# A change to a kernel

A Trainium2 kernel in raw Bass. Each change is traced through the code before it is run; then its result is given, and at the end why.

## The inputs

From the reference program:

~~~python
D_MODEL = 1024
BATCH = 1
SEQ = 512
DEPTH = 2
CHUNK = 64
QBLOCK = 128
N_A = DEPTH // 2
N_B = DEPTH - N_A
FOX_HEADS = 16
FOX_HEAD_DIM = 64
FOX_WIDTH = FOX_HEADS * FOX_HEAD_DIM
MLA_HEADS = 16
MLA_NOPE = 128
MLA_ROPE = 64
MLA_V = 128
KV_LORA = 256
Q_LORA = 768
ROPE_THETA = 10000.0
D_FF = 2816
CONV_W = 3
EPS = 1e-6
N_EVEN = (DEPTH + 1) // 2
N_ODD = DEPTH // 2
NSA_HEADS = 8
HEAD_DIM = 64
KV_GROUPS = 2
HEADS_PER_GROUP = NSA_HEADS // KV_GROUPS
N_BRANCH = 3
CMP_BLOCK = 32
CMP_STRIDE = 16
CMP_HIDDEN = 128
SEL_BLOCK = 64
SEL_TOPK = 8
WINDOW = 512
Q_BLOCK = 128
FORCE_BONUS = 1e4
NEG = -1e30
POOL_WIDTH = D_MODEL // 2
POOL_WINDOWS = (2, 4, 8, 16)
POOL_GROUPS = len(POOL_WINDOWS)
POOL_GROUP_DIM = POOL_WIDTH // POOL_GROUPS
NSA_WIDTH = NSA_HEADS * HEAD_DIM
KV_WIDTH = KV_GROUPS * HEAD_DIM
GATE_WIDTH = NSA_HEADS * N_BRANCH
IN_WIDTH = NSA_WIDTH + N_BRANCH * 2 * KV_WIDTH + GATE_WIDTH + POOL_WIDTH
MIX_WIDTH = NSA_WIDTH + POOL_WIDTH
CONV_WIDTH = 31
def setup_inputs(seed=0):
    out = dict(first_inputs(seed))
    for name, value in second_inputs(seed + 1).items():
        if name != "x":
            out[name + "_2"] = value
    return out
def setup_inputs(seed=0):
    import zlib
    import numpy as np
    out = dict(_drawn_inputs(seed))
    spreads = {}
    factors = {'fox_norm': 8.0,
     'kv_in_norm': 8.0,
     'kv_norm': 8.0,
     'mla_norm': 8.0,
     'q_norm': 8.0,
     'ffn_norm': 4.072,
     'ffn_conv_b': 8.0,
     'cmp_pos_k_2': 22.455,
     'conv_b_pw1_2': 5.916,
     'conv_b_dw_2': 3.107,
     'conv_ln_b_2': 6.224,
     'conv_b_pw2_2': 3.853}
    for name, (base, spread) in spreads.items():
        noise = np.random.default_rng([zlib.crc32(name.encode()), seed]).standard_normal(out[name].shape)
        drawn = base * np.exp(spread * noise) if base else spread * noise
        out[name] = __import__('jax').numpy.asarray(drawn.astype(out[name].dtype))
    for name, factor in factors.items():
        out[name] = (out[name] * factor).astype(out[name].dtype)
    return out
~~~

## The kernel

This version passes the check below. Parts that the changes do not touch are left out, as marked.

~~~python
from contextlib import ExitStack
import numpy as np
import concourse.bass as bass
from concourse import mybir
F = mybir.dt.float32
R = mybir.dt.float32r
ALU = mybir.AluOpType
ACT = mybir.ActivationFunctionType
AX = mybir.AxisListType.X
P = 128
T = 512
TT = T // P
D = 1024
KD = D // P
SLAB = KD * P
RAW = 2
RING = 4
HID = 2816
KH = HID // P
FOX_H, DH = 16, 64
FOX_PAIRS = FOX_H // 2
MLA_H, NOPE, ROPE, LAT, QLAT = 16, 128, 64, 256, 768
KL, KQ = LAT // P, QLAT // P
NSA_H = 8
CMP, STRIDE, SEL = 32, 16, 64
# ... lines 26 to 37 left out
SLAB_AT = {}
NSLABS = 0
for _name, _n in SLABS:
    SLAB_AT[_name] = NSLABS
# ... lines 42 to 44 left out
NCOLS = 0
# ... lines 46 to 56 left out
NSIDE = 512
NGATE = 3 * NSA_H
NCMPCOL = 32
NCMPTAB = NSA_H * TT * NCMPCOL
ALIBI_W = T + STRIDE
class Plan:
    def __init__(self):
        self.base, self.steps, self.reps, self.total = {}, {}, {}, 0
    def stage(self, name, steps, reps=1):
        assert name not in self.base and len(set(steps)) == len(steps), name
        self.base[name], self.steps[name], self.reps[name] = self.total, list(steps), reps
        self.total += len(steps) * reps
    def after(self, name, step, turn=0):
        return turn * len(self.steps[name]) + (self.base[name] + self.steps[name].index(step) + 1)
    def before(self, name):
        return self.base[name]
    def end(self, name):
        return self.base[name] + len(self.steps[name]) * self.reps[name]
# ... lines 75 to 83 left out
    return [f"sc{h}b1", f"sc{h}b0", f"sc{h}b2"]
def max_vec(h):
# ... lines 86 to 92 stand in the diff
        act.stage(name + ".stat", ["root"] + (["root_cols"] if cols else []))
        vec.stage(name + ".stat", ["rstd"] + (["rstd_cols"] if cols else []))
# ... lines 95 to 102 left out
    def glu_in(name, conv):
        pe.stage(name, [], KH // 2)
        a = ["tapg", "tapv", "silu", "hi"] if conv else ["silu", "hi"]
        v = ["ug", "uv", "c1g", "c1v", "c2g", "c2v", "mul", "lo"] if conv else ["ug", "uv", "mul", "lo"]
# ... lines 107 to 122 stand in the diff
    v_max = max_vec(0) + max_vec(1)
    v_norm = ["rc0", "on0", "rc1", "on1", "olo"]
    pe_max = attn_pe(0) + attn_pe(1)
    pe_sc = score_pe(0) + score_pe(1)
# ... lines 127 to 133 stand in the diff
    for name, reps, two in (("fox_loop", 3, twice), ("fox_peel", 1, lambda s: [f"{x}.0" for x in s])):
        pe.stage(name, two(pe_body), reps)
# ... lines 136 to 140 left out
    vec.stage("fox_last", v_norm)
    out_layer("fox_out")
    norm_stats("ffn0")
# ... lines 144 to 151 stand in the diff
              "rstd_l", "ln0", "ln1", "lo_l0", "lo_l1"] + [f"{s}{j}" for j in range(KQ) for s in ("q", "q_lo")]
              + ["rstd_q", "cos_q", "sin_q"])
# ... lines 154 to 157 left out
    for half in "ab":
# ... lines 159 to 233 left out
    norm_stats("sw1")
    glu_in("sw1_in", False)
    out_layer("sw1_out", False)
# ... lines 237 to 250 stand in the diff
        w_lo = [sb(f"w_lo{n}", [P, SLAB], R) for n in range(RING)]
        rstd = sb("rstd", [P, T])
# ... lines 253 to 257 left out
        cols = sb("cols", [P, NCOLS])
        mats = sb("mats", [P, 3, P])
        ident = mats[:, 0, :]
# ... lines 261 to 264 left out
        side_raw = root
# ... lines 266 to 270 left out
        with ExitStack() as fox:
            o_hi = sb("fox_o_hi", [P, KD, T], R, fox)
            o_lo = sb("fox_o_lo", [P, KD, T], R, fox)
            fx = dict(
                v=sb("fox_v", [P, TT, D], F, fox),
                q_raw=sb("fox_q_raw", [P, T], F, fox), k_raw=sb("fox_k_raw", [P, T], F, fox),
# ... lines 277 to 285 left out
                negc=sb("fox_negc", [P, T], F, fox), negc_r=sb("fox_negc_r", [P, T], R, fox),
                negc_col=sb("fox_negc_col", [P, TT, FOX_H], F, fox),
# ... lines 288 to 296 left out
        with ExitStack() as mla:
            ml = dict(
# ... lines 299 to 302 left out
                q_raw=sb("mla_q_raw", [P, T], F, mla), rot=sb("mla_rot", [P, T], F, mla),
# ... lines 304 to 321 left out
        with ExitStack() as nsa:
            sb("nsa_under", [P, 2 * KD * T], F, nsa)
            ns = dict(
                o_hi=sb("nsa_o_hi", [P, KD, T], R, nsa), o_lo=sb("nsa_o_lo", [P, KD, T], R, nsa),
                q_raw=sb("nsa_q_raw", [P, NSA_H // 2, T], F, nsa),
                k_raw=sb("nsa_k_raw", [P, 2, 2, T], F, nsa),
# ... lines 328 to 337 left out
            ns.update(
                bk=sb("nsa_bk", [P, 2, T + STRIDE], F, misc), blk=sb("nsa_blk", [P, 16, 2, NCMPCOL], F, misc),
# ... lines 340 to 363 left out
        with ExitStack() as conf:
# ... lines 365 to 372 left out
                diag=[sb(f"conf_diag{c}", [P, PE_TAPS, P], F, conf) for c in range(2)],
# ... lines 374 to 380 stand in the diff
        slab_used = sem("slab_used")
        act_done = sem("act_done")
        vec_done = sem("vec_done")
        pool_done = sem("pool_done")
        pe_done = sem("pe_done")
        out_stored = sem("out_stored")
        tables_loaded = sem("tables_loaded")
        def kvq_slabs(t):
            return KD * (t + 1) // 6
# ... lines 390 to 410 stand in the diff
                    sp.dma_start(raw[n][:, :], stream[bass.ds(RAW * i + n, 1), :, :].rearrange("a p n -> (a p) n"))\
                        .then_inc(raw_loaded[n], 16)
            for n in range(0, KD, 2):
                sp.wait_ge(vec_done, V.after("final", f"y{n + 1}"))
                sp.dma_start(out_dram[:, n:n + 2, :], x[:, n:n + 2, :]).then_inc(out_stored, 16)
            sp.wait_ge(out_stored, 16 * KD // 2)
        @block.gpsimd
        def _(pool):
            order = [0]
            def own(plan_stage, step, turn=0):
                n = G.after(plan_stage, step, turn) - 1
                if isinstance(n, int) and n == 0:
                    return
                pool.wait_ge(pool_done, n)
            def zero_sum(name, read):
                own(name + ".zero", "zero")
                if read:
                    pool.wait_ge(pe_done, M.end(read + ".stat"))
# ... lines 429 to 553 left out
        def _(act):
            def own(plan_stage, step, turn=0):
                n = A.after(plan_stage, step, turn) - 1
                if isinstance(n, int) and n == 0:
                    return
                act.wait_ge(act_done, n)
            def split_hi(s0, turn=0, per=0):
                if isinstance(turn, int) and s0 + per * turn >= NSLABS:
                    return
                act.wait_ge(raw_loaded[s0 % RAW], 16 * (s0 // RAW + 1) + turn * (16 * per // RAW))
                if s0 >= RING:
                    act.wait_ge(slab_used, s0 - RING + 1 + turn * per)
                nc.scalar.activation(w_hi[s0 % RING][:, :], raw[s0 % RAW][:, :], ACT.Copy).then_inc(hi_ready, 1)
            def norm_unit(name, c, n, gain, turn=0, full=True, need=None):
                own(name, f"hi{c}" if full else f"sq{c}", turn)
                if need:
                    act.wait_ge(*need)
                if name != "x_in" or c >= 2:
                    act.wait_ge(pool_done, G.after(name, f"acc{c}", turn) - 2)
                if full:
                    nc.scalar.activation(h_hi[:, bass.ds(n, 1), :], x[:, bass.ds(n, 1), :], ACT.Copy,
                                         scale=col(gain, n)).then_inc(act_done, 1)
                nc.scalar.activation(sq[c % 2][:, :], x[:, bass.ds(n, 1), :], ACT.Square).then_inc(act_done, 1)
            def stats(name, width, cols_too=False):
                own(name + ".stat", "root")
                act.wait_ge(pe_done, M.after(name + ".stat", "sum"))
                nc.scalar.activation(root[:, :], bank[7][:, :], ACT.Sqrt, bias=col("eps"),
                                     scale=1.0 / width).then_inc(act_done, 1)
                if cols_too:
                    own(name + ".stat", "root_cols")
                    act.wait_ge(pe_done, M.after(name + ".stat", "cols"))
                    nc.scalar.activation(root_col[:, :], bank[6][:, 0:TT], ACT.Sqrt, bias=col("eps"),
                                         scale=1.0 / width).then_inc(act_done, 1)
            def out_layer(name, gain, full=True):
# ... lines 588 to 596 left out
                    half(1)
# ... lines 598 to 614 stand in the diff
            s = SLAB_AT["fox_v"]
# ... lines 616 to 625 left out
            act.wait_ge(vec_done, V.after("fox_v", "na"))
            nc.scalar.activation(fx["q_raw"][0:FOX_H, :], fx["na"][0:FOX_H, 0:T], ACT.Exp).then_inc(act_done, 1)
# ... lines 628 to 631 left out
            def fox_proj(name, sfx, turn, s0, per):
                split_hi(s0 + RING, turn, per)
                own(name, "qhi" + sfx, turn)
                act.wait_ge(vec_done, V.after(name, "qt" + sfx, turn))
                nc.scalar.activation(fx["q_hi"][:, :], fx["q_raw"][:, :], ACT.Copy).then_inc(act_done, 1)
                split_hi(s0 + 1 + RING, turn, per)
                for h in range(2):
                    own(name, f"khi{h}{sfx}", turn)
                    act.wait_ge(vec_done, V.after(name, "kt" + sfx, turn))
                    nc.scalar.activation(fx["k_hi"][h][h * DH:(h + 1) * DH, :], fx["k_raw"][h * DH:(h + 1) * DH, :],
                                         ACT.Copy).then_inc(act_done, 1)
            def fox_exps(name, sfx, turn, pair):
                for h in range(2):
                    for n, b, at in SCORE_TILES:
                        own(name, f"exp{h}t{n}{sfx}", turn)
                        act.wait_ge(pe_done, M.after(name, f"sc{h}b{b}{sfx}", turn))
                        w = (TT - n) * P
                        nc.scalar.activation(fx["prob"][h][:, PROB_AT[n]:PROB_AT[n] + w],
                                             bank[SLOT[h][b]][:, at:at + w], ACT.Exp,
                                             bias=fx["negc_col"][:, n, bass.ds(2 * pair + h, 1)]).then_inc(act_done, 1)
            def fox_out_hi(name, sfx, turn, pair):
                own(name, "ohi" + sfx, turn)
                act.wait_ge(vec_done, V.after(name, "on1" + sfx, turn))
# ... lines 655 to 661 stand in the diff
                    fox_proj("fox_loop", f".{c}", i, s + 2 + 2 * c, 4)
# ... lines 663 to 669 left out
            def glu_in(name, conv):
# ... lines 671 to 843 left out
            def nsa_group(i):
                name = "nsa_attn"
                def step(what, dst, src, *waits, **kw):
# ... lines 847 to 940 left out
        def _(dve):
            def own(plan_stage, step, turn=0):
                n = V.after(plan_stage, step, turn) - 1
                if isinstance(n, int) and n == 0:
                    return
                dve.wait_ge(vec_done, n)
            def split_lo(s0, turn=0, per=0):
                if isinstance(turn, int) and s0 + per * turn >= NSLABS:
                    return
                dve.wait_ge(hi_ready, s0 + 1 + turn * per)
                nc.vector.tensor_tensor(w_lo[s0 % RING][:, :], raw[s0 % RAW][:, :],
                                        w_hi[s0 % RING][:, :].bitcast(F), ALU.subtract).then_inc(lo_ready, 1)
            def norm_lo(name, c, n, gain, turn=0):
                own(name, f"lo{c}", turn)
                dve.wait_ge(act_done, A.after(name, f"hi{c}", turn))
                nc.vector.scalar_tensor_tensor(h_lo[:, bass.ds(n, 1), :], x[:, bass.ds(n, 1), :], col(gain, n),
                                               h_hi[:, bass.ds(n, 1), :].bitcast(F), ALU.mult, ALU.subtract)\
                    .then_inc(vec_done, 1)
            def stats(name, cols_too=False):
                own(name + ".stat", "rstd")
                dve.wait_ge(act_done, A.after(name + ".stat", "root"))
                nc.vector.reciprocal(rstd[:, :], root[:, :]).then_inc(vec_done, 1)
                if cols_too:
                    own(name + ".stat", "rstd_cols")
                    dve.wait_ge(act_done, A.after(name + ".stat", "root_cols"))
                    nc.vector.reciprocal(rstd_col[:, :], root_col[:, :]).then_inc(vec_done, 1)
            def out_layer(name, gain, full=True, bias=None):
# ... lines 968 to 987 left out
                    half(1)
# ... lines 989 to 1002 stand in the diff
                split_lo(s + c + RING)
            hs = slice(0, FOX_H)
            own("fox_v", "z0")
            dve.wait_ge(pe_done, M.after("fox_v", "f"))
            nc.vector.tensor_tensor(fx["z"][hs, :], rstd[hs, :], bank[4][hs, :], ALU.mult).then_inc(vec_done, 1)
# ... lines 1008 to 1011 left out
            nc.vector.scalar_tensor_tensor(fx["na"][hs, 0:T], fx["z"][hs, :], -1.0, fx["z"][hs, :], ALU.mult, ALU.min)\
                .then_inc(vec_done, 1)
            own("fox_v", "logf")
            dve.wait_ge(act_done, A.after("fox_v", "ln"))
            nc.vector.scalar_tensor_tensor(fx["na"][hs, 0:T], fx["z"][hs, :], 0.0, fx["k_raw"][hs, :], ALU.min,
                                           ALU.subtract).then_inc(vec_done, 1)
            own("fox_v", "scan")
            dve.wait_ge(pool_done, G.after("fox_v", "ones_row"))
            nc.vector.tensor_tensor_scan(fx["negc"][hs, :], fx["ones_row"][hs, :], fx["na"][hs, 0:T], 0.0, ALU.mult,
# ... lines 1021 to 1037 stand in the diff
                nc.vector.tensor_tensor(fx["q_lo"][:, :], fx["q_raw"][:, :], fx["q_hi"][:, :].bitcast(F),
                                        ALU.subtract).then_inc(vec_done, 1)
                for h in range(2):
                    own(name, f"sel{h}{sfx}", turn)
                    nc.vector.tensor_scalar(fx["sel"][h][:, :], ones[:, :], mats[:, 0, bass.ds(2 * pair + h, 1)], None,
                                            ALU.mult).then_inc(vec_done, 1)
# ... lines 1044 to 1060 stand in the diff
                nc.vector.tensor_tensor(
                    b["diag"][h][:, :, :], mats[:, 0:1, :].broadcast_to([P, TT, P]),
                    b["negm"][h][:, :].rearrange("p (t o) -> p t o", o=1).broadcast_to([P, TT, P]),
# ... lines 1064 to 1070 stand in the diff
                    sums = slice((1 - h) * DH, (2 - h) * DH)
                    own(name, f"rc{h}{sfx}", turn)
                    dve.wait_ge(pe_done, M.after(name, f"pv{h}{sfx}", turn))
                    nc.vector.reciprocal(fx["rec"][hs, :], bank[h][sums, :]).then_inc(vec_done, 1)
# ... lines 1075 to 1078 left out
                dve.wait_ge(act_done, A.after(name, "ohi" + sfx, turn))
                nc.vector.tensor_tensor(fox_o[1][:, bass.ds(pair, 1), :], fx["o"][:, :],
# ... lines 1081 to 1087 stand in the diff
                    fox_max("fox_loop", f".{c}", i)
                    fox_norm("fox_loop", f".{c}", i, 2 * i + c)
            fox_proj("fox_peel", ".0", 0, s + 14, 0, FOX_PAIRS - 1)
# ... lines 1091 to 1094 left out
            def glu_in(name, conv):
                if conv:
                    dve.wait_ge(pool_done, G.end("pad" + name[3]))
# ... lines 1098 to 1265 left out
                        nc.vector.tensor_tensor(ns["bk"][h * DH:(h + 1) * DH, g, 0:T - h],
                                                rstd[g * DH:(g + 1) * DH, h:T], bank[n][g * DH:(g + 1) * DH, h:T],
                                                ALU.mult).then_inc(vec_done, 1)
# ... lines 1269 to 1344 left out
                    nc.vector.scalar_tensor_tensor(ns["q_raw"][:, 2 * g + j, :], bank[4 * g + j][:, :], DH ** -0.5, rstd[:, :],
                                                   ALU.mult, ALU.mult).then_inc(vec_done, 1)
# ... lines 1347 to 1351 left out
                        nc.vector.tensor_tensor(ns["k_raw"][h * DH:(h + 1) * DH, g, b, :], rstd[b * DH:(b + 1) * DH, :],
                                                bank[4 * g + 2][b * DH:(b + 1) * DH, :], ALU.mult).then_inc(vec_done, 1)
# ... lines 1354 to 1496 left out
        def _(pe):
            def mm(out, lhs, rhs, start, stop):
                return nc.tensor.matmul(out, lhs, rhs, start=start, stop=stop)
# ... lines 1500 to 1507 left out
            def tile_of(name, out, s0, moving, parts=(KD,), turn=0, per=0, needs=None):
                k = 0
                total = sum(parts)
                for j, n in enumerate(parts):
                    pe.wait_ge(lo_ready, s0 + j + 1 + turn * per)
                    for c in range(n):
                        if needs and needs(k):
                            pe.wait_ge(*needs(k))
                        last = mm3(out, wtile((s0 + j) % RING, c * P), chunk(moving, k), k == 0, k == total - 1)
                        k += 1
                    last.then_inc(slab_used, 1)
            def stats(name, summed, cols_too=False):
                pe.wait_ge(pool_done, G.end(summed))
                mm(bank[7][:, :], ones[:, :], sq_sum[:, :], True, True).then_inc(pe_done, 1)
                if cols_too:
                    for t in range(TT):
# ... lines 1524 to 1543 stand in the diff
                           k == 0, k == KD - 1)
# ... lines 1545 to 1558 stand in the diff
                    out = bank[SLOT[h][bk]][:, at:at + w]
                    for j, (q, k) in enumerate(zip(qs, ks)):
                        mm(out, q[:, n * P:(n + 1) * P], k[:, 0:w], j == 0, False)
# ... lines 1562 to 1584 left out
            def fox_max(name, sfx, turn, h):
# ... lines 1586 to 1596 stand in the diff
                fox_max("fox_first", "", 0, h_)
# ... lines 1598 to 1613 stand in the diff
            with pe.Fori(0, 3) as i:
# ... lines 1615 to 1618 left out
            pe.wait_ge(pool_done, G.end("fox_peel"))
            pe.wait_ge(vec_done, V.end("fox_peel"))
            for h_ in range(2):
                fox_pv(h_)
            def out_layer(name, moving, needs):
                parts = OUT[name]
                s0 = SLAB_AT[name]
                for n in range(KD):
                    if n >= 2:
# ... lines 1628 to 1649 stand in the diff
                s, at = divmod(i, 6)
                s += SLAB_AT["mla_kvq"]
                if at == 0:
                    pe.wait_ge(lo_ready, s + 1)
                if t == 0:
                    pe.wait_ge(*normed("ffn0_out")(k))
# ... lines 1656 to 1661 left out
                if at == 5:
# ... lines 1663 to 1668 stand in the diff
                        last = mm(bank[7][:, :], ones[:, :], sq[j][:, :], j == 0, j == KL - 1)
                    last.then_inc(pe_done, 1)
            pe.wait_ge(act_done, A.after("mla_kvq", "root_l"))
            for j in range(KQ):
                pe.wait_ge(act_done, A.after("mla_kvq", f"q_sq{j}"))
                mm(bank[7][:, :], ones[:, :], sq[j % 2][:, :], j == 0, j == KQ - 1).then_inc(pe_done, 1)
            ql, lat = (ml["ql_hi"], ml["ql_lo"]), (ml["l_hi"], ml["l_lo"])
            def mla_step(name, turn, s0, per, prev):
# ... lines 1677 to 1682 left out
                pe.wait_ge(lo_ready, s0 + 4 + turn * per)
                kv = (s0 + 3) % RING
                for hd, step in ((0, "n1"), (1, "rb1")):
                    pe.wait_ge(vec_done, V.after(name, step, turn))
# ... lines 1687 to 1689 left out
                if prev:
                    pe.wait_ge(vec_done, V.after(name, "k1lo", turn))
                    pe.wait_ge(pool_done, G.after(name, "s0a", turn) - 1)
# ... lines 1693 to 1708 left out
                for hd in range(2):
                    pe.wait_ge(vec_done, V.after(name, f"dg{hd}", turn))
                    scores(ml, hd, [((ml["k_hi"][hd], ml["k_lo"][hd]), (ml["qn_hi"][hd], ml["qn_lo"][hd])),
                                    ((ml["kr_hi"][hd], ml["kr_lo"][hd]), (ml["qr_hi"], ml["qr_lo"]))], 1)
            def mla_pv(hd):
                values(bank[1][:, :], lambda n: ml["v"][:, n, hd, :], ml["prob"][hd]).then_inc(pe_done, 1)
                mm(bank[0][:, :], ones[:, :], ml["psum"][hd][:, :], True, True).then_inc(pe_done, 1)
            for half in "ab":
                s = SLAB_AT["mla_" + half]
                name = f"mla_{half}_"
                if half == "a":
                    pe.wait_ge(vec_done, V.end("mla_kvq"))
# ... lines 1721 to 1723 left out
                pe.wait_ge(pool_done, G.end(name + "loop"))
                mla_pv(0)
# ... lines 1726 to 1733 stand in the diff
            s = SLAB_AT["nsa_misc"]
# ... lines 1735 to 1737 left out
            pe.wait_ge(act_done, A.end("nsa.stat"))
# ... lines 1739 to 1743 left out
            for n, kv in enumerate("kv"):
                pe.wait_ge(vec_done, V.after("nsa_misc", "lo" + kv))
# ... lines 1746 to 1779 left out
            def nsa_group(i):
# ... lines 1781 to 1814 left out
                for u in range(5):
                    j, b = u // 2, u % 2
                    if u:
                        pe.wait_ge(act_done, A.after(name, f"exp1t2.{u - 1}", i))
                        pe.wait_ge(vec_done, V.after(name, f"on1.{u - 1}" if u > 1 else "acc1", i))
                        if u == 1:
                            pe.wait_ge(pool_done, G.after(name, "vz1", i))
# ... lines 1822 to 1828 left out
                    if u < 4:
                        for h_ in range(2):
                            pe.wait_ge(vec_done, V.after(name, f"dg{h_}.{u}", i))
                            scores(ns, h_, [((ns["k_hi"][b][h_], ns["k_lo"][b][h_]), (ns["q_hi"][j], ns["q_lo"][j]))])
            pe.wait_ge(act_done, A.end("nsa_attn.zero"))
# ... lines 1834 to 1843 stand in the diff
                    if not first:
# ... lines 1845 to 1850 stand in the diff
                for k in range(PE_TAPS):
# ... lines 1852 to 1863 left out
            pe.wait_ge(pool_done, G.end("pw1"))
            mm(bank[7][:, :], ones[:, :], sq_sum[:, :], True, True).then_inc(pe_done, 1)
            for n in range(KD):
# ... lines 1867 to 1874 stand in the diff
    "fox_out": (KD,), "ffn0_out": HID_SPLIT, "mla_out_a": (KD,),
    "mla_out_b": (KD,), "ffn1_out": HID_SPLIT, "nsa_out": (KD,),
# ... lines 1877 to 1900 left out
    ws["fox_out"] = pack(tiles_in_order(w["w_fox_out"][0]), [8] * 8)
    ckv, half = w["w_dkv"], ROPE // 2
    x1, x2 = ckv[:, LAT:LAT + half], ckv[:, LAT + half:]
    ws["mla_kvq"] = pack(tiles_in_order(ckv[:, :LAT]) + tiles_in_order(np.concatenate([x1, x1, x2, x2], axis=1))
                         + tiles_in_order(w["w_dq"][0]), [6] * 12)
# ... lines 1906 to 1917 left out
    ws["mla_out_b"] = pack(tiles_in_order(o[D:]), [8] * 8)
# ... lines 1919 to 1923 left out
    ws["pw1"] = interleave(pack(tiles_in_order(w["conv_w_pw1_2"][0][:, :D]), [8] * 8),
                           pack(tiles_in_order(w["conv_w_pw1_2"][0][:, D:]), [8] * 8))
    ws["pw2"] = pack(tiles_in_order(w["conv_w_pw2_2"][0]), [8] * 8)
# ... lines 1927 to 1931 left out
    ws["nsa_out"] = pack(tiles_in_order(w["mix_w_out_2"][0]), [8] * 8)
# ... lines 1933 to 1944 left out
def constants(w):
    cols = np.zeros((P, NCOLS), np.float32)
# ... lines 1947 to 1975 left out
    mats = np.zeros((P, 3, P), np.float32)
# ... lines 1977 to 1980 left out
    end = np.arange(NCMPCOL) * STRIDE + CMP - 1
# ... lines 1982 to 1994 left out
def side_weights(w):
    side = np.zeros((P, NSIDE), np.float32)
# ... lines 1997 to 1999 left out
    put("w_f", f.reshape(KD, P, FOX_H).transpose(1, 0, 2).reshape(P, -1))
    g = w["nsa_w_in_2"][0][:, 1280:1304]
# ... lines 2002 to 2008 stand in the diff
    arrays = layout(w)
    nc = bacc.Bacc("TRN2", target_bir_lowering=False, num_devices=1)
    aps = [nc.dram_tensor(n, a.shape, F, kind="ExternalInput").ap() for n, a in arrays.items()]
    out = nc.dram_tensor("out_t", (P, KD, T), F, kind="ExternalOutput").ap()
    build(nc, *aps, out)
    r = run_bass_kernel_spmd(nc, [arrays], core_ids=[0])
    y = r.results[0]["out_t"]
    return np.ascontiguousarray(y.transpose(2, 1, 0).reshape(1, T, D))
def layout(w):
    ws = weight_stream(w)
    stream = np.zeros((NSLABS, P, SLAB), np.float32)
# ... lines 2020 to 2023 left out
    cols, mats, rows, tab = constants(w)
# ... lines 2025 to 2027 left out
~~~

## The check

Each version is built for the chip and then run in the instruction-level simulator with its race detector on. The run must end, and the outputs must be finite and agree with the reference within bounds. A version can fail by a data race, a semaphore race, a deadlock, NaN or inf, wrong values, a read of memory that it has not written, or a refusal by the build. The simulator fills memory that was never written with NaN and refuses most reads of bytes that still belong to an earlier tile.

## Change 1, to the kernel above

~~~diff
--- before.py
+++ after.py
@@ -86,7 +86,7 @@
     return [f"mx{h}t{n}" for n, _, _ in MAX_TILES] + [f"dg{h}"]
 def exp_act(h):
     return [f"exp{h}t{n}" for n, _, _ in SCORE_TILES]
-def make_plans():
+def make_plans(stages):
     act, vec, pool, pe = Plan(), Plan(), Plan(), Plan()
     def norm_stats(name, cols=False):
         pe.stage(name + ".stat", ["sum"] + (["cols"] if cols else []))
@@ -107,16 +107,16 @@
         act.stage(name, [f"{s}{c}" for c in range(2) for s in a], KH // 2)
         vec.stage(name, [f"{s}{c}" for c in range(2) for s in v], KH // 2)
     pool.stage("init", ["ones", "ones_r", "zero_negc"])
-    act.stage("init", ["ident", "mask0", "mask1", "side"])
-    vec.stage("init", ["side"])
     pool.stage("x_in.zero", ["zero"])
     act.stage("x_in", [f"{s}{c}" for c in range(KD) for s in ("hi", "sq")])
     vec.stage("x_in", [f"lo{c}" for c in range(KD)])
+    act.stage("init", ["ident", "mask0", "mask1", "side"])
+    vec.stage("init", ["side"])
     pool.stage("x_in", [f"acc{c}" for c in range(KD)])
     norm_stats("fox", cols=True)
     pe.stage("fox_v", ["f", "negc_cols"])
     act.stage("fox_v", [f"v0t{t}" for t in range(TT)] + ["e", "ln"] + [f"v1t{t}" for t in range(TT)])
-    vec.stage("fox_v", ["z0", "z", "na", "logf", "scan", "negc_r", "negc_cols"])
+    vec.stage("fox_v", ["z0", "z", "na", "logf", "scan", "negc_r"])
     pool.stage("fox_v", ["vones", "ones_row", "zk0l", "zk1l", "zk0h", "zk1h"])
     v_proj = ["qt", "qlo", "sel0", "sel1", "kt", "klo0", "klo1"]
     a_proj = ["qhi", "khi0", "khi1"]
@@ -127,7 +127,9 @@
     pe_body = ["pv0"] + pe_max + ["pv1"] + pe_sc
     pe.stage("fox_first", pe_max + pe_sc)
     act.stage("fox_first", a_proj + exp_act(0) + exp_act(1))
-    vec.stage("fox_first", v_proj + v_max)
+    vec.stage("fox_first", v_proj)
+    vec.stage("fox_cols", ["negc_cols"])
+    vec.stage("fox_first_max", v_max)
     pool.stage("fox_first", ["vp0", "vp1"])
     def twice(steps):
         return [f"{s}.{c}" for c in range(2) for s in steps]
@@ -144,8 +146,9 @@
     pool.stage("pad0", ["pad0", "pad1"])
     glu_in("ffn0_in", True)
     out_layer("ffn0_out")
+    pe.stage("mla_t0", ["t0"])
     norm_stats("mla")
-    pe.stage("mla_kvq", ["t0", "t1", "lat_sum", "t3", "t4", "t6", "t7"] + [f"q_sum{j}" for j in range(KQ)])
+    pe.stage("mla_kvq", ["t1", "lat_sum", "t3", "t4", "t6", "t7"] + [f"q_sum{j}" for j in range(KQ)])
     act.stage("mla_kvq", [f"h_hi{n}" for n in range(KD)] + ["sq_l0", "sq_l1", "kr_hi0", "kr_hi1", "root_l", "hi_l0", "hi_l1"]
               + [f"{s}{j}" for j in range(KQ) for s in ("q_hi", "q_sq")] + ["root_q"])
     vec.stage("mla_kvq", [f"h_lo{n}" for n in range(KD)] + ["l0", "l1", "kra", "krb0", "krb1", "krs", "krn", "kr_lo0", "kr_lo1",
@@ -237,14 +240,14 @@
     norm_stats("final")
     vec.stage("final", [f"y{n}" for n in range(KD)])
     return act, vec, pool, pe
-def build(nc, stream, xt_dram, cols_dram, mats_dram, side_dram, rows_dram, tab_dram, out_dram):
+def build(nc, stream, xt_dram, cols_dram, mats_dram, side_dram, rows_dram, tab_dram, out_dram, upto=None):
     ctx = ExitStack()
     with ctx:
         def sb(name, shape, dt=F, scope=ctx):
             return scope.enter_context(nc.sbuf_tensor(name, shape, dt))
         def sem(name):
             return ctx.enter_context(nc.semaphore(name))
-        A, V, G, M = make_plans()
+        A, V, G, M = make_plans(None)
         x = sb("x", [P, KD, T])
         raw = [sb(f"raw{n}", [P, SLAB]) for n in range(RAW)]
         w_hi = [sb(f"w_hi{n}", [P, SLAB], R) for n in range(RING)]
@@ -374,7 +377,8 @@
             )
         bank = [ctx.enter_context(nc.psum_tensor(f"bank{n}", [P, T], F)) for n in range(8)]
         const_loaded = sem("const_loaded")
-        x_loaded = sem("x_loaded")
+        gain_loaded = sem("gain_loaded")
+        x_loaded = [sem(f"x_loaded{n}") for n in range(KD)]
         raw_loaded = [sem(f"raw_loaded{n}") for n in range(RAW)]
         hi_ready = sem("hi_ready")
         lo_ready = sem("lo_ready")
@@ -390,21 +394,22 @@
         def kvq_done(t):
             if KD * (t + 1) % 6 == 0:
                 return slab_used, SLAB_AT["mla_kvq"] + kvq_slabs(t)
-            return pe_done, M.after("mla_kvq", f"t{t}")
+            return pe_done, M.after("mla_kvq" if t else "mla_t0", f"t{t}")
         KVQ_BANK = (0, 1, 2, 3, 4, 5, 6, 0, 1)
         def col(name, n=0, count=1):
             return cols[:, bass.ds(COLS[name] + n, count)]
         block = ctx.enter_context(nc.Block())
         @block.sync
         def _(sp):
-            for n in range(RAW):
-                sp.dma_start(raw[n][:, :], stream[n, :, :]).then_inc(raw_loaded[n], 16)
-                if n == 0:
-                    sp.dma_start(x[:, :, :], xt_dram).then_inc(x_loaded, 16)
-                    sp.dma_start(cols[:, :], cols_dram).then_inc(const_loaded, 16)
-                    sp.dma_start(mats[:, :, :], mats_dram).then_inc(const_loaded, 16)
-                    sp.dma_start(side_raw[:, :], side_dram).then_inc(const_loaded, 16)
-            last = NSLABS
+            sp.dma_start(cols[:, 0:KD], cols_dram[:, 0:KD]).then_inc(gain_loaded, 16)
+            for n in range(KD):
+                sp.dma_start(x[:, n, :], xt_dram[:, n, :]).then_inc(x_loaded[n], 16)
+                if n < RAW:
+                    sp.dma_start(raw[n][:, :], stream[n, :, :]).then_inc(raw_loaded[n], 16)
+            sp.dma_start(mats[:, :, :], mats_dram).then_inc(const_loaded, 16)
+            sp.dma_start(side_raw[:, :], side_dram).then_inc(const_loaded, 16)
+            sp.dma_start(cols[:, KD:], cols_dram[:, KD:]).then_inc(const_loaded, 16)
+            last = NSLABS if upto is None else SLAB_AT[upto] + RING
             with sp.Fori(1, last // RAW) as i:
                 for n in range(RAW):
                     sp.wait_ge(lo_ready, RAW * i + (n - RAW + 1))
@@ -598,17 +603,18 @@
                 else:
                     with act.Fori(0, 2) as i:
                         half(i)
-            for s in range(RING):
-                split_hi(s)
+            act.wait_ge(gain_loaded, 16)
+            for n in range(KD):
+                act.wait_ge(x_loaded[n], 16)
+                norm_unit("x_in", n, n, "fox_norm")
+                if n % 2 == 0:
+                    split_hi(n // 2)
             act.wait_ge(const_loaded, 48)
             for step, dst, src in (("ident", ident_r[:, :], ident), ("mask0", mask_r[0][:, :], mats[:, 1, :]),
                                    ("mask1", mask_r[1][:, :], mats[:, 2, :]),
                                    ("side", side_hi[:, :], side_raw[:, :])):
                 own("init", step)
                 nc.scalar.activation(dst, src, ACT.Copy).then_inc(act_done, 1)
-            act.wait_ge(x_loaded, 16)
-            for n in range(KD):
-                norm_unit("x_in", n, n, "fox_norm")
             act.wait_ge(vec_done, V.after("init", "side"))
             stats("fox", D, True)
             act.wait_ge(vec_done, V.after("fox.stat", "rstd_cols"))
@@ -655,7 +661,7 @@
                 nc.scalar.activation(fox_o[0][:, bass.ds(pair, 1), :], fx["o"][:, :], ACT.Copy).then_inc(act_done, 1)
             s = SLAB_AT["fox_qk"]
             fox_proj("fox_first", "", 0, s, 0)
-            act.wait_ge(vec_done, V.after("fox_v", "negc_cols"))
+            act.wait_ge(vec_done, V.after("fox_cols", "negc_cols"))
             fox_exps("fox_first", "", 0, 0)
             with act.Fori(0, 3) as i:
                 for c in range(2):
@@ -989,14 +995,14 @@
                 else:
                     with dve.Fori(0, 2) as i:
                         half(i)
-            for s in range(RING):
-                split_lo(s)
+            for n in range(KD):
+                norm_lo("x_in", n, n, "fox_norm")
+                if n % 2 == 0:
+                    split_lo(n // 2)
             own("init", "side")
             dve.wait_ge(act_done, A.after("init", "side"))
             nc.vector.tensor_tensor(side_lo[:, :], side_raw[:, :], side_hi[:, :].bitcast(F), ALU.subtract)\
                 .then_inc(vec_done, 1)
-            for n in range(KD):
-                norm_lo("x_in", n, n, "fox_norm")
             stats("fox", True)
             s = SLAB_AT["fox_v"]
             for c in range(4):
@@ -1021,17 +1027,13 @@
                                          ALU.subtract).then_inc(vec_done, 1)
             own("fox_v", "negc_r")
             nc.vector.tensor_copy(fx["negc_r"][hs, :], fx["negc"][hs, :]).then_inc(vec_done, 1)
-            own("fox_v", "negc_cols")
-            dve.wait_ge(pe_done, M.after("fox_v", "negc_cols"))
-            nc.vector.tensor_copy(fx["negc_col"][:, :, :].rearrange("p t h -> p (t h)"), bank[5][:, 0:TT * FOX_H])\
-                .then_inc(vec_done, 1)
             for c in range(4):
                 split_lo(s + 4 + c + RING)
             def fox_proj(name, sfx, turn, s0, per, pair):
                 split_lo(s0 + RING, turn, per)
                 own(name, "qt" + sfx, turn)
                 dve.wait_ge(slab_used, s0 + 1 + turn * per)
-                nc.vector.scalar_tensor_tensor(fx["q_raw"][:, :], bank[0][:, :], DH ** -0.5, rstd[:, :], ALU.mult,
+                nc.vector.scalar_tensor_tensor(fx["q_raw"][:, :], bank[2][:, :], DH ** -0.5, rstd[:, :], ALU.mult,
                                                ALU.mult).then_inc(vec_done, 1)
                 own(name, "qlo" + sfx, turn)
                 dve.wait_ge(act_done, A.after(name, "qhi" + sfx, turn))
@@ -1044,17 +1046,17 @@
                 split_lo(s0 + 1 + RING, turn, per)
                 own(name, "kt" + sfx, turn)
                 dve.wait_ge(slab_used, s0 + 2 + turn * per)
-                nc.vector.tensor_tensor(fx["k_raw"][:, :], rstd[:, :], bank[1][:, :], ALU.mult).then_inc(vec_done, 1)
+                nc.vector.tensor_tensor(fx["k_raw"][:, :], rstd[:, :], bank[3][:, :], ALU.mult).then_inc(vec_done, 1)
                 for h in range(2):
                     own(name, f"klo{h}{sfx}", turn)
                     dve.wait_ge(act_done, A.after(name, f"khi{h}{sfx}", turn))
                     hs = slice(h * DH, (h + 1) * DH)
                     nc.vector.tensor_tensor(fx["k_lo"][h][hs, :], fx["k_raw"][hs, :], fx["k_hi"][h][hs, :].bitcast(F),
                                             ALU.subtract).then_inc(vec_done, 1)
-            def head_max(b, name, h, sfx, turn):
+            def head_max(b, name, h, sfx, turn, pe_name=None):
                 for n, bk, at in MAX_TILES:
                     own(name, f"mx{h}t{n}{sfx}", turn)
-                    dve.wait_ge(pe_done, M.after(name, f"max{h}b{bk}{sfx}", turn))
+                    dve.wait_ge(pe_done, M.after(pe_name or name, f"max{h}b{bk}{sfx}", turn))
                     nc.vector.tensor_reduce(b["negm"][h][:, n:n + 1], bank[SLOT[h][bk]][:, at:at + (n + 1) * P], AX,
                                             ALU.max, negate=True).then_inc(vec_done, 1)
                 own(name, f"dg{h}{sfx}", turn)
@@ -1064,7 +1066,7 @@
                     ALU.mult).then_inc(vec_done, 1)
             def fox_max(name, sfx, turn):
                 for h in range(2):
-                    head_max(fx, name, h, sfx, turn)
+                    head_max(fx, name, h, sfx, turn, name.replace("_max", ""))
             def fox_norm(name, sfx, turn, pair):
                 for h in range(2):
                     hs = slice(h * DH, (h + 1) * DH)
@@ -1081,7 +1083,11 @@
                                         fox_o[0][:, bass.ds(pair, 1), :].bitcast(F), ALU.subtract).then_inc(vec_done, 1)
             s = SLAB_AT["fox_qk"]
             fox_proj("fox_first", "", 0, s, 0, 0)
-            fox_max("fox_first", "", 0)
+            own("fox_cols", "negc_cols")
+            dve.wait_ge(pe_done, M.after("fox_v", "negc_cols"))
+            nc.vector.tensor_copy(fx["negc_col"][:, :, :].rearrange("p t h -> p (t h)"), bank[0][:, 0:TT * FOX_H])\
+                .then_inc(vec_done, 1)
+            fox_max("fox_first_max", "", 0)
             with dve.Fori(0, 3) as i:
                 for c in range(2):
                     fox_proj("fox_loop", f".{c}", i, s + 2 + 2 * c, 4, 2 * i + (c + 1))
@@ -1524,20 +1530,21 @@
                         last = mm(bank[6][:, t:t + 1], sq_sum[:, t * P:(t + 1) * P], ones[:, 0:1], True, True)
                     last.then_inc(pe_done, 1)
             h = (h_hi, h_lo)
-            pe.wait_ge(pool_done, G.end("init"))
-            stats("fox", "x_in", True)
-            pe.wait_ge(vec_done, V.end("x_in"))
             s = SLAB_AT["fox_v"]
             def fox_v_half(half):
                 for c in range(4):
                     pe.wait_ge(lo_ready, s + 4 * half + c + 1)
                     for k in (2 * c, 2 * c + 1):
+                        if half == 0:
+                            pe.wait_ge(vec_done, V.after("x_in", f"lo{k}"))
                         for t in range(TT):
                             tok = slice(t * P, (t + 1) * P)
                             last = mm3(bank[t][:, :], (h_hi[:, k, tok], h_lo[:, k, tok]),
                                        wtile((s + c) % RING, (k % 2) * T, T), k == 0, k == KD - 1)
                     last.then_inc(slab_used, 1)
             fox_v_half(0)
+            stats("fox", "x_in", True)
+            pe.wait_ge(vec_done, V.after("init", "side"))
             for k in range(KD):
                 at = SIDE["w_f"] + k * FOX_H
                 last = mm3(bank[4][0:FOX_H, :], (side_hi[:, at:at + FOX_H], side_lo[:, at:at + FOX_H]), chunk(h, k),
@@ -1545,14 +1552,9 @@
             last.then_inc(pe_done, 1)
             pe.wait_ge(act_done, A.after("fox_v", f"v0t{TT - 1}"))
             fox_v_half(1)
-            pe.wait_ge(vec_done, V.after("fox_v", "scan"))
-            for t in range(TT):
-                last = mm(bank[5][:, t * FOX_H:(t + 1) * FOX_H], fx["negc"][0:FOX_H, t * P:(t + 1) * P],
-                          ident[0:FOX_H, 0:FOX_H], True, True)
-            last.then_inc(pe_done, 1)
             def fox_proj(s0, turn, per):
-                tile_of("fox", bank[0][:, :], s0, h, turn=turn, per=per)
-                tile_of("fox", bank[1][:, :], s0 + 1, h, turn=turn, per=per)
+                tile_of("fox", bank[2][:, :], s0, h, turn=turn, per=per)
+                tile_of("fox", bank[3][:, :], s0 + 1, h, turn=turn, per=per)
             def max_scores(b, h, qs, ks, table=None, mask=0):
                 for n, bk, at in MAX_TILES:
                     w = (n + 1) * P
@@ -1586,11 +1588,16 @@
                 pe.wait_ge(vec_done, V.after(name, f"sel{h}{sfx}", turn))
                 max_scores(fx, h, [fx["q_hi"]], [fx["k_hi"][h]], fx["negc_r"])
             def fox_scores(name, sfx, turn, h):
-                pe.wait_ge(vec_done, V.after(name, f"dg{h}{sfx}", turn))
+                pe.wait_ge(vec_done, V.after("fox_first_max" if name == "fox_first" else name, f"dg{h}{sfx}", turn))
                 scores(fx, h, [((fx["k_hi"][h], fx["k_lo"][h]), (fx["q_hi"], fx["q_lo"]))])
             s = SLAB_AT["fox_qk"]
             pe.wait_ge(act_done, A.after("fox_v", f"v1t{TT - 1}"))
             fox_proj(s, 0, 0)
+            pe.wait_ge(vec_done, V.after("fox_v", "scan"))
+            for t in range(TT):
+                last = mm(bank[0][:, t * FOX_H:(t + 1) * FOX_H], fx["negc"][0:FOX_H, t * P:(t + 1) * P],
+                          ident[0:FOX_H, 0:FOX_H], True, True)
+            last.then_inc(pe_done, 1)
             pe.wait_ge(pool_done, G.after("fox_v", "zk1h"))
             pe.wait_ge(act_done, A.after("fox_first", "khi1"))
             for h_ in range(2):
@@ -1598,16 +1605,15 @@
             for h_ in range(2):
                 fox_scores("fox_first", "", 0, h_)
             def fox_step(name, sfx, turn, s0, per):
+                pe.wait_ge(act_done, A.after(name, "qhi" + sfx, turn) - 1 - 5)
+                fox_proj(s0, turn, per)
+                pe.wait_ge(pool_done, G.after(name, "vp0" + sfx, turn) - 1)
+                pe.wait_ge(act_done, A.after(name, "qhi" + sfx, turn) - 1)
                 pe.wait_ge(vec_done, V.after(name, "qt" + sfx, turn) - 2)
-                fox_proj(s0, turn, per)
-                pe.wait_ge(act_done, A.after(name, "qhi" + sfx, turn) - 5)
-                pe.wait_ge(pool_done, G.after(name, "vp0" + sfx, turn) - 1)
-                pe.wait_ge(vec_done, V.after(name, "qt" + sfx, turn))
                 fox_pv(0)
                 pe.wait_ge(act_done, A.after(name, "khi1" + sfx, turn))
                 fox_max(name, sfx, turn, 0)
                 fox_max(name, sfx, turn, 1)
-                pe.wait_ge(vec_done, V.after(name, "kt" + sfx, turn))
                 fox_pv(1)
                 fox_scores(name, sfx, turn, 0)
                 fox_scores(name, sfx, turn, 1)
@@ -1628,22 +1634,27 @@
                         pe.wait_ge(vec_done, V.after(name, f"x{(n - 2) % 4}", (n - 2) // 4))
                     tile_of(name, bank[4 + n % 2][:, :], s0 + n * len(parts), moving, parts,
                             needs=needs if n == 0 else None)
-            def glu_in(name, moving, source):
-                with pe.Fori(0, KH // 2) as i:
+            def glu_in(name, moving, source, stat):
+                def turn(i):
                     for c in range(2):
                         for n, step in ((0, "ug"), (1, "uv")):
-                            pe.wait_ge(vec_done, V.after(name, f"{step}{c}", i) - len(V.steps[name]))
+                            first = isinstance(i, int) and c == 0 and n == 0
+                            if not isinstance(i, int):
+                                pe.wait_ge(vec_done, V.after(name, f"{step}{c}", i) - len(V.steps[name]))
                             tile_of(name, bank[2 * c + n][:, :], SLAB_AT[name] + 2 * c + n, moving, (KD,), i, 4,
-                                    source if c == 0 and n == 0 else None)
+                                    source if first else None)
+                            if first:
+                                stats(*stat)
+                turn(0)
+                with pe.Fori(1, KH // 2) as i:
+                    turn(i)
             def normed(name):
                 return lambda k: (vec_done, V.after(name, f"lo{k % 4}", k // 4))
             def glu(name):
                 return lambda k: (vec_done, V.after(name, f"lo{k % 2}", k // 2)) if k in (0, 19, 20, 21) else None
             out_layer("fox_out", fox_o, lambda k: (vec_done, V.end("fox_last")) if k == KD - 1 else None)
-            stats("ffn0", "fox_out")
-            glu_in("ffn0_in", h, normed("fox_out"))
+            glu_in("ffn0_in", h, normed("fox_out"), ("ffn0", "fox_out"))
             out_layer("ffn0_out", (act_hi, act_lo), glu("ffn0_in"))
-            stats("mla", "ffn0_out")
             hq = (ml["o_hi"], ml["o_lo"])
             for i in range(9 * KD):
                 t, k = divmod(i, KD)
@@ -1663,6 +1674,8 @@
                     last.then_inc(slab_used, 1)
                 elif k == KD - 1:
                     last.then_inc(pe_done, 1)
+                if t == 0 and k == KD - 1:
+                    stats("mla", "ffn0_out")
                 if t == 2 and k == KD - 1:
                     for j in range(KL):
                         pe.wait_ge(act_done, A.after("mla_kvq", f"sq_l{j}"))
@@ -1726,8 +1739,7 @@
                 pe.wait_ge(vec_done, V.after(name + "last", "on0"))
                 mla_pv(1)
                 out_layer("mla_out_" + half, hq, lambda k: (vec_done, V.end(name + "last")) if k == 0 else None)
-            stats("ffn1", "mla_out_b")
-            glu_in("ffn1_in", h, normed("mla_out_b"))
+            glu_in("ffn1_in", h, normed("mla_out_b"), ("ffn1", "mla_out_b"))
             out_layer("ffn1_out", (act_hi, act_lo), glu("ffn1_in"))
             stats("x2", "ffn1_out")
             stats("nsa", "x2", True)
@@ -1834,10 +1846,8 @@
             with pe.Fori(0, 2) as i:
                 nsa_group(i)
             out_layer("nsa_out", ob, lambda k: (vec_done, V.end("nsa_attn")) if k == 0 else None)
-            stats("sw0", "nsa_out")
-            glu_in("sw0_in", h, normed("nsa_out"))
+            glu_in("sw0_in", h, normed("nsa_out"), ("sw0", "nsa_out"))
             out_layer("sw0_out", (act_hi, act_lo), glu("sw0_in"))
-            stats("pw1", "sw0_out")
             s = SLAB_AT["pw1"]
             def pw1_tiles(c, turn, first=False):
                 for n in range(2):
@@ -1845,6 +1855,8 @@
                         pe.wait_ge(vec_done, V.after("pw1", ("ua", "ug")[n] + str(c), turn) - len(V.steps["pw1"]))
                     tile_of("pw1", bank[2 * c + n][:, :], s + 2 * c + n, h, (KD,), turn, 4,
                             normed("sw0_out") if first and n == 0 else None)
+                    if first and n == 0:
+                        stats("pw1", "sw0_out")
             def pw1_taps(c, turn):
                 pe.wait_ge(vec_done, V.after("pw1", f"z{c}", turn))
                 pe.wait_ge(act_done, A.after("pw1", f"diag{PE_TAPS - 1}_{c}", turn))
@@ -1867,8 +1879,7 @@
                 pe.wait_ge(act_done, A.after("ln", f"sq{n}"))
                 mm(bank[7][:, :], ones[:, :], sq[n % 2][:, :], n == 0, n == KD - 1).then_inc(pe_done, 1)
             out_layer("pw2", (cf["o_hi"], cf["o_lo"]), lambda k: (vec_done, V.after("ln", f"lo{k}")))
-            stats("sw1", "pw2")
-            glu_in("sw1_in", h, normed("pw2"))
+            glu_in("sw1_in", h, normed("pw2"), ("sw1", "pw2"))
             out_layer("sw1_out", (act_hi, act_lo), glu("sw1_in"))
             stats("final", "sw1_out")
 OUT = {
@@ -2002,7 +2013,7 @@
     put("w_gate", g.reshape(KD, P, 24).transpose(1, 0, 2).reshape(P, -1))
     side[:, SIDE["w2"]:SIDE["w2"] + P + DH] = np.concatenate([w["cmp_k_w2_2"][0]] * 2 + [w["cmp_v_w2_2"][0]], axis=1)
     return side
-def kernel(**inputs):
+def kernel(upto=None, **inputs):
     import concourse.bacc as bacc
     from concourse.bass_utils import run_bass_kernel_spmd
     w = {k: np.asarray(v) for k, v in inputs.items()}
~~~

### Trace

1. Hunks in order.
- Plan: `init` moves behind `x_in` on ACT and DVE. `negc_cols` leaves `fox_v` for a stage `fox_cols`, placed between `fox_first` and `fox_first_max`. `t0` becomes `mla_t0`, before `mla.stat`.
- `x_loaded` becomes eight semaphores and `gain_loaded` is added. `kvq_done` follows the renamed stage.
- SP: `cols[:, 0:KD]` loads first, then x by chunk with raw slabs 0 and 1, then mats, side and `cols[:, KD:]`.
- ACT and DVE prologues: norm units interleave with splits 0..3, and the init copies come later. ACT's exps wait on `fox_cols`.
- DVE: projections are read from banks 2 and 3. The negc copy comes from bank 0. `head_max` takes `pe_name`.
- PE: `fox_v_half(0)` goes before stats, the negc matmuls go to bank 0 after the first projection, and `fox_step` waits are reordered.
- PE: stats now follow the first tile in `glu_in`, mla t0 and pw1. An unused `upto` appears.

2. Do plan counts match emission? ACT emits hi/sq for eight chunks (1..16), then ident, mask0, mask1, side (17..20). DVE emits lo0..lo7 (1..8), then side (9). Both match the moved `init` stages. `own("init", "ident")` waits for 16. At the first step n is 0 and `own` returns. The pool's order is unchanged.

3. Are the prologue loads covered? `act.wait_ge(gain_loaded, 16)` and `x_loaded[n]` at 16 each name one DMA at its full count. `const_loaded` at 48 is the full total of three DMAs. DVE reads x and the gain only after `A.after(name, "hi{c}")`, so it inherits both waits. The gain must lie in columns 0..7; the `COLS` table is left out, so this is not shown. `eps` is read after the 48. `side_raw` is `root`; the Sqrt that overwrites it still waits on `V.after("init", "side")`, now 9.

4. Could the interleave lock up? The splits fall at n = 0, 2, 4, 6, giving slabs 0, 1, 2, 3. `split_hi(2)` needs `raw_loaded[0]` at 32, whose DMA waits `lo_ready` at 1 (i=1, n=0). DVE produces that after lo0 and hi_ready 1, while ACT is at chunk 1. `split_hi(3)` needs lo_ready 2, which follows lo2 and hi_ready 2. ACT's pool wait at c=2 is for acc0, which depends on an earlier sq. There is no cycle.

5. PE start: `fox_v_half(0)` waits `lo_ready` c+1 and `lo{k}`, and writes banks 0..3. The dropped `G.end("init")` guarded `ones`, first used in stats, which waits on the later `G.end("x_in")`. The side matmuls wait on `V.after("init", "side")`. The negc matmuls read `ident` from mats, whose load ACT has awaited before side_hi. ACT's fox stat waits on PE's sum, and PE's first half needs only DVE lo7 and lo_ready 4, both ahead of any stat.

6. negc in bank 0: PE passes `v1t3` before projecting, so ACT's reads of banks 0..3 are over. It then waits for `scan`. The pe_done order is f, negc_cols, then fox_first's max steps, as in the plan. DVE copies after its fox_first projections and before `fox_first_max`, matching V. The copy does not depend on PE's max scores, and its `pe_done` target precedes them. ACT's exps wait on the copy.

7. Does pv0 overwrite bank 0 during that copy? The wait before it is `V.after(name, "qt"...) - 2`. At loop turn 0 this is everything before qt except `dg1`, hence includes the copy. At sfx .1, at later turns and in the peel it leaves out only the preceding `olo`, so `rc0`, `on0`, `rc1` and `on1`, the readers of banks 0 and 1, are finished. The removed waits on qt and kt before pv0 and pv1 guarded projections in those banks, which no longer live there.

8. Are banks 2 and 3 free when a later projection starts? PE waits `A.after(qhi) - 1 - 5`. At the first loop step the preceding step, fox_first, ends in eight exps, so head 0's first three are complete and its fourth may run; the loop's ACT plan is left out. `score_pe` finishes b1, b0, b2, and nsa's wait on `exp1t2` before starting the next unit indicates t2 is last. With widths 512, 384, 256, 128 over three banks, t2 alone on b2 fits. Banks 0 and 1 belong to pv, so scores occupy 2..7; `SLOT` itself is left out. If head 0's b0 and b1 are 2 and 3, the offset is exact, and ACT and PE touch different banks. The PSUM page's collision rule is then respected.

9. Are projections read before max scores overwrite them? PE waits `khi1`. ACT's khi needs `kt` (bank 3), and its earlier qhi needs `qt` (bank 2). The same wait stands in fox_first. It also follows every previous exp, so the other score banks are free. `q_hi` is rewritten after `slab_used` of a projection issued behind the old scores; the TensorE page gives matmul completion in program order.

10. Would DVE lag create a cycle? The projection no longer waits for the previous norm; DVE's norm needs pv steps already issued. Slabs are split RING ahead. In fox_first, slabs 8 and 9 are split before DVE reaches qt. This stays acyclic.

11. The name changes: `head_max` owns in `fox_first_max` and waits PE under `fox_first`, where `max{h}b{bk}` exists. `fox_scores` reads `dg{h}` under `fox_first_max`; sel remains in `fox_first`. Loop and peel names are untouched by `replace`.

12. `glu_in`: turn 0 drops its bank waits. Before ffn0, `V.end("fox_last")` was awaited; before ffn1, `V.end(name + "last")`; before sw0, `V.end("nsa_attn")`; before sw1, the `ln` lo steps. The first tile also waits for its normed chunks. Thus banks 0..3 have no reader. Turn 1 waits for ug/uv of turn 0, and turn 10 for turn 9. `stats` writes bank 7 and is the only pe_done increment there. Its first tile needs one slab, split in the section before by the ring-ahead pattern; out_layer's exact lines are left out.

13. mla: chunks 0..7 use slab s fully and two tiles of s+1. The plain pe_done increment for t0 comes at k=7, then `stats("mla")`, matching `mla_t0` then `mla.stat`. t2 and t5 and t8 still use slab_used. `kvq_done(0)` names the new stage. pw1's stats follow its first tile, before any taps.

14. Weighing: no fault appears in printed lines. The riskiest access is the PE projection into banks 2 and 3 while ACT's remaining exps run, held by `pe.wait_ge(act_done, A.after(name, "qhi" + sfx, turn) - 1 - 5)`. The residual doubt is the unseen SLOT, COLS and pool waits. The forecast is a pass, with a PSUM race as the main alternative.

Verdict before the run: it passes the check (chance of passing: 85 in 100).

### Result

The version passed the check.

## Why change 1 passed

A near version failed with a data race:

~~~text
PsumBankConflict: PSUM bank conflict (core 0): PE WRITE(bank2) and the earlier Activation READ(bank2) both use PSUM bank 2, partitions 0-31, and nothing orders them: the earlier instruction is Activation instruction #52 and engine PE is only synchronized with Activation instructions through #51.
Prior Instruction I-1041 : ACT Activation wait:S[pe_done]>=12 out=[dt.float32@fox_prob0_set:[[1280, 128], [1, 512]]] in=[dt.float32@bank2_set:[[512, 128], [1, 512]], dt.float32@fox_negc_col_set:[[64, 128], [1, 1]], 1, 0] func=ActivationFunctionType.Exp  update:S[act_done]++1
[cut]
~~~

From that version to this one:

~~~diff
--- before.py
+++ after.py
@@ -147,6 +147,7 @@
     glu_in("ffn0_in", True)
     out_layer("ffn0_out")
+    pe.stage("mla_t0", ["t0"])
     norm_stats("mla")
-    pe.stage("mla_kvq", ["t0", "t1", "lat_sum", "t3", "t4", "t6", "t7"] + [f"q_sum{j}" for j in range(KQ)])
+    pe.stage("mla_kvq", ["t1", "lat_sum", "t3", "t4", "t6", "t7"] + [f"q_sum{j}" for j in range(KQ)])
     act.stage("mla_kvq", [f"h_hi{n}" for n in range(KD)] + ["sq_l0", "sq_l1", "kr_hi0", "kr_hi1", "root_l", "hi_l0", "hi_l1"]
               + [f"{s}{j}" for j in range(KQ) for s in ("q_hi", "q_sq")] + ["root_q"])
@@ -394,5 +395,5 @@
             if KD * (t + 1) % 6 == 0:
                 return slab_used, SLAB_AT["mla_kvq"] + kvq_slabs(t)
-            return pe_done, M.after("mla_kvq", f"t{t}")
+            return pe_done, M.after("mla_kvq" if t else "mla_t0", f"t{t}")
         KVQ_BANK = (0, 1, 2, 3, 4, 5, 6, 0, 1)
         def col(name, n=0, count=1):
@@ -1605,5 +1606,5 @@
                 fox_scores("fox_first", "", 0, h_)
             def fox_step(name, sfx, turn, s0, per):
-                pe.wait_ge(act_done, A.after(name, "qhi" + sfx, turn) - 1 - 6)
+                pe.wait_ge(act_done, A.after(name, "qhi" + sfx, turn) - 1 - 5)
                 fox_proj(s0, turn, per)
                 pe.wait_ge(pool_done, G.after(name, "vp0" + sfx, turn) - 1)
~~~

The tightest place is the projection in `fox_step`, now in banks 2 and 3, issued while ACT may still run the previous step's exps. At loop turn 0, `A.after(name, "qhi" + sfx, turn) - 1` is 43: 35 ACT increments through fox_first's khi1, then eight exps. Minus 5 gives 38, so three of head 0's exps are complete.

The near version subtracted 6, giving 37. Its message names exactly the third exp: output `fox_prob0_set`, 512 wide, reading bank 2. Its wait `pe_done>=12` fits `sc0b0` (2 stat, f, negc_cols, 6 max, b1, b0). Instruction #52 is increment 38 plus 14 weight splits, and PE was synchronized only through #51. PE's write to bank 2 was therefore unordered with that read.

The fourth exp, t2 on b2, may still run in this version, but in another bank. That b1 is bank 3 is likely: the message shows only bank 2, and `SLOT` is not printed.

The rule is that two engines may not touch one PSUM bank and quadrant unordered. It comes from the message and from the skill page on PSUM, which calls such a collision a hardware error. The chip was not run.

The trace in hindsight. The forecast was right. Step 8 holds the place where the near version failed: at the first loop step offset 5 leaves three of head 0's exps complete, and the near version's message confirms that the third is the one that matters.

Step 8 rested on left-out lines: `SLOT`, `SCORE_TILES`, the rest of the score order and the loop's ACT plan. The message settles that head 0's b0 is bank 2 and holds the 512-wide t0. Bank 3 for b1 stays an inference. Step 3's gain columns, step 12's slab lead and the pool waits also rested on unprinted lines; the pass shows no fault there in the simulator.

To carry over. When a matmul target moves to banks that another engine is still draining and its wait is a count minus a constant, list the increments left out and check that none of them reads a target bank.
